# A change to a kernel

A Trainium2 kernel in Tile. Each change is traced through the code before it is run; then its result is given, and at the end why.

## The inputs

From the reference program:

~~~python
D_MODEL = 1024
BATCH = 1
SEQ = 256
DEPTH = 1
N_META = 16
CHUNK = 128
META_PAD = (-N_META) % CHUNK
RET_HEADS = 8
RET_DK = 64
RET_DV = 128
RET_QK_W = RET_HEADS * RET_DK
RET_V_W = RET_HEADS * RET_DV
MLA_HEADS = 8
MLA_Q_RANK = 384
MLA_KV_RANK = 256
MLA_NOPE = 64
MLA_ROPE = 32
MLA_DV = 64
MLA_QK = MLA_NOPE + MLA_ROPE
D_FF = ((-(-8 * D_MODEL // 3) + 255) // 256) * 256
ROPE_BASE = 10000.0
RMS_EPS = 1e-6
GN_EPS = 1e-5
SPLIT_SIZES = (RET_QK_W, RET_QK_W, RET_V_W, RET_V_W, MLA_Q_RANK, MLA_KV_RANK, MLA_ROPE, D_MODEL, D_MODEL)
SPLIT_IDX = tuple(int(s) for s in np.cumsum(SPLIT_SIZES)[:-1])
D_IN = int(sum(SPLIT_SIZES))
DEPTH_2 = 2
N_EVEN = (DEPTH_2 + 1) // 2
N_ODD = DEPTH_2 // 2
MIX_W = D_MODEL
A_WIDTH = MIX_W // 2
A_GROUPS = 8
A_GDIM = A_WIDTH // A_GROUPS
B_WIDTH = MIX_W // 2
B_HEADS = 8
B_HDIM = B_WIDTH // B_HEADS
QBLOCK = 128
C_HEADS = 4
C_V = MIX_W // C_HEADS
C_QK = C_V // 2
C_CHUNK = 128
CONV_W = 4
D_FF_2 = 4 * D_MODEL
EPS = 1e-6
def setup_inputs(seed=0):
    out = dict(first_inputs(seed))
    for name, value in second_inputs(seed + 1).items():
        if name != "x":
            out[name + "_2"] = value
    return out
def setup_inputs(seed=0):
    import zlib
    import numpy as np
    out = dict(_drawn_inputs(seed))
    spreads = {}
    factors = {'norm_mix_w': 2.985,
     'ret_gn_w': 6.405,
     'mla_q_norm_w': 8.0,
     'mla_kv_norm_w': 8.0,
     'norm_ffn_w': 3.245,
     'sg_ln_g_2': 3.972,
     'sg_ln_b_2': 8.0,
     'sb_q_norm_g_2': 5.48,
     'sb_k_norm_g_2': 5.459,
     'od_conv_b_2': 8.0,
     'od_i_b_2': 64.0,
     'od_out_norm_g_2': 3.643}
    for name, (base, spread) in spreads.items():
        noise = np.random.default_rng([zlib.crc32(name.encode()), seed]).standard_normal(out[name].shape)
        drawn = base * np.exp(spread * noise) if base else spread * noise
        out[name] = jnp.asarray(drawn.astype(out[name].dtype))
    for name, factor in factors.items():
        out[name] = (out[name] * factor).astype(out[name].dtype)
    return out
~~~

## The kernel

This version passes the check below. Parts that the changes do not touch are left out, as marked.

~~~python
import numpy as np
from contextlib import ExitStack
import concourse.bass as bass
import concourse.tile as tile
from concourse import mybir
F32 = mybir.dt.float32
F32R = mybir.dt.float32r
I32 = mybir.dt.int32
AF = mybir.ActivationFunctionType
ALU = mybir.AluOpType
AX = mybir.AxisListType
PSUM = bass.MemoryType.PSUM
D = 1024
T = 256
NM = 16
NA = T + NM
KT = [(0, 96), (96, 96), (192, 80)]
D_FF = 2816
BLK = 1024
_S = np.cumsum([0, 512, 512, 1024, 1024, 384, 256, 32, 1024, 1024])
RQ, RK, RV, RG, CQ, CKV, KR, GRET, GMLA = [int(v) for v in _S[:-1]]
W_NAMES = ["w_in", "w_ret_out", "w_uq", "w_uk", "w_uv", "w_mla_out", "w_o", "w_ffn_gate", "w_ffn_up",
           "w_ffn_down", "ev_w_in_2", "ev_w_out_2", "mlp_w1_2", "mlp_w2_2", "od_w_in_2", "od_w_out_2"]
def _fm(name, layer, k0, nk, cols, group=2):
    out = []
    for g in range(0, len(cols), group):
        for kt in range(nk):
            for c in cols[g:g + group]:
                out.append((name, layer, k0 + kt * 128, c))
    return out
def _nat(name, layer, nk, c0, n):
    out = []
    for c in range(c0, c0 + n, 512):
        for kt in range(nk):
            out.append((name, layer, kt * 128, np.arange(c, c + 512)))
    return out
def _cols(c0, n):
    return [np.arange(c, c + 128) for c in range(c0, c0 + n, 128)]
def _uq_cols():
    nope = [np.concatenate([np.arange(h * 96, h * 96 + 64) for h in (2 * f, 2 * f + 1)]) for f in range(4)]
    rope = [np.concatenate([np.arange(h * 96 + 64, h * 96 + 96) for h in range(4 * f, 4 * f + 4)]) for f in range(2)]
    return nope + rope
def stream_plan():
    p = []
    p += _fm("w_in", 0, 0, 8, _cols(CKV, 256))
    p += [("w_in", 0, kt * 128, np.arange(KR, KR + 32)) for kt in range(8)]
    p += _fm("w_in", 0, 0, 8, _cols(CQ, 384), 3)
    p += _fm("w_in", 0, 0, 8, _cols(RK, 512), 1)
    p += _fm("w_in", 0, 0, 8, _cols(RQ, 512))
    p += _fm("w_in", 0, 0, 8, _cols(RV, 1024), 1)
    p += _fm("w_uk", 0, 0, 2, _cols(0, 512), 1)
    p += _nat("w_uv", 0, 2, 0, 512)
    p += _fm("w_uq", 0, 0, 3, _uq_cols())
    p += _nat("w_in", 0, 8, RG, 1024)
    p += _fm("w_in", 0, 0, 8, _cols(GRET, 1024))
    p += _fm("w_in", 0, 0, 8, _cols(GMLA, 1024))
    for g in range(4):
        p += _fm("w_ret_out", 0, 0, 8, _cols(g * 256, 256))
        p += _fm("w_mla_out", 0, 0, 4, _cols(g * 256, 256))
    p += _fm("w_o", 0, 0, 8, _cols(0, 1024))
    for f in range(22):
        for kt in range(8):
# ... lines 63 to 70 stand in the diff
    p += _fm("ev_w_out_2", 0, 512, 4, _cols(0, 1024))
    p += _fm("mlp_w1_2", 0, 0, 8, _cols(0, 4096))
    p += _fm("mlp_w2_2", 0, 0, 32, _cols(0, 1024))
    gates = np.full(64, -1)
    gates[0:4] = 3072 + np.arange(4)
    gates[32:36] = 3076 + np.arange(4)
    for h in range(4):
        p += _fm("od_w_in_2", 0, 0, 8, _cols(h * 128, 128) + _cols(512 + h * 128, 128))
        if h == 0:
            p += [("od_w_in_2", 0, kt * 128, gates) for kt in range(8)]
    p += _nat("od_w_in_2", 0, 8, 1024, 1024)
    p += _fm("od_w_in_2", 0, 0, 8, _cols(2048, 1024))
    p += _fm("od_w_out_2", 0, 0, 6, _cols(0, 1024), 8)
    p += _fm("od_w_out_2", 0, 768, 2, _cols(0, 1024))
    p += _fm("mlp_w1_2", 1, 0, 8, _cols(0, 4096))
    p += _fm("mlp_w2_2", 1, 0, 32, _cols(0, 768))
    p += _fm("mlp_w2_2", 1, 0, 32, _cols(768, 256), 1)
    return p
def place(plan):
    pos, offs = 0, []
    for _, _, _, cols in plan:
        w = len(cols)
        if pos // BLK != (pos + w - 1) // BLK:
            pos = (pos // BLK + 1) * BLK
        offs.append(pos)
        pos += w
    return offs, -(-pos // BLK)
PLAN = stream_plan()
OFFS, NBLK = place(PLAN)
def pack_weights(inp):
    out = np.zeros((128, NBLK * BLK), np.float32)
    for (name, layer, k0, cols), o in zip(PLAN, OFFS):
        w = inp[name][layer]
        if cols[0] >= 0 and cols[-1] - cols[0] == len(cols) - 1:
            out[:, o:o + len(cols)] = w[k0:k0 + 128, cols[0]:cols[-1] + 1]
        else:
            ok = np.nonzero(cols >= 0)[0]
            out[:, o + ok] = w[k0:k0 + 128, cols[ok]]
    return np.ascontiguousarray(out.reshape(128, NBLK, BLK).transpose(1, 0, 2))
VEC = [("g1", 8), ("gn", 8), ("qn", 3), ("kvn", 2), ("g2", 8), ("gf", 8), ("gm0", 8), ("gp0", 8), ("gm1", 8),
       ("gp1", 8), ("qg", 1), ("kg", 1), ("cw", 32), ("cb", 8), ("ib", 1), ("fb", 1), ("og", 8), ("df", 8), ("db", 8)]
VOFF, _o = {}, 0
for _n, _w in VEC:
    VOFF[_n] = (_o, _w)
    _o += _w
NVEC = _o
def _ft(v):
    return v.reshape(-1, 128).T
def pack_vec(i):
    rep = lambda v: np.broadcast_to(v[None], (128, v.shape[0]))
    d = {"g1": _ft(i["norm_mix_w"][0]), "gn": _ft(i["ret_gn_w"][0]), "qn": _ft(i["mla_q_norm_w"][0]),
         "kvn": _ft(i["mla_kv_norm_w"][0]), "g2": _ft(i["norm_ffn_w"][0]), "gf": _ft(i["norm_final_w"]),
         "gm0": _ft(i["mix_norm_g_2"][0]), "gp0": _ft(i["mlp_norm_g_2"][0]), "gm1": _ft(i["mix_norm_g_2"][1]),
         "gp1": _ft(i["mlp_norm_g_2"][1]), "qg": np.tile(i["sb_q_norm_g_2"][0], 2)[:, None],
         "kg": np.tile(i["sb_k_norm_g_2"][0], 2)[:, None],
         "cw": i["od_conv_w_2"][0].reshape(4, 8, 128).transpose(2, 1, 0).reshape(128, 32),
         "cb": _ft(i["od_conv_b_2"][0]), "ib": np.repeat(i["od_i_b_2"][0], 32)[:, None],
         "fb": np.repeat(i["od_f_b_2"][0], 32)[:, None], "og": _ft(i["od_out_norm_g_2"][0]),
         "df": rep(i["ret_decay_fwd"][0]), "db": rep(i["ret_decay_bwd"][0])}
    return np.ascontiguousarray(np.concatenate([d[n] for n, _ in VEC], 1))
def pack_even(i):
    w = i["sg_w_2"][0].transpose(2, 0, 1).reshape(128, 1024)
    b = np.repeat(i["sg_b_2"][0].reshape(4, 2, 1, 128), 64, 2).reshape(4, 128, 128).transpose(1, 0, 2).reshape(128, 512)
    g = np.broadcast_to(i["sg_ln_g_2"][0][None], (128, 512))
    c = np.broadcast_to(i["sg_ln_b_2"][0][None], (128, 512))
    return np.ascontiguousarray(np.concatenate([w, b, g, c], 1))
def constants():
    a = np.arange(128)
    k, m = a[:, None], a[None, :]
    eye = (k == m)
    rotm = np.zeros((128, 128))
    rotm[(m // 32 == k // 32) & (m % 32 < 16) & (k == m + 16)] = -1
    rotm[(m // 32 == k // 32) & (m % 32 >= 16) & (k == m - 16)] = 1
    negtri = -(k >= m).astype(np.float32)
    mask0 = np.concatenate([np.where(k >= m, -1e30, 0), np.zeros((128, 128))], 1)
    tri01 = (k <= m)
    h4 = np.arange(4)[None, :]
    sel4 = (k == 32 * h4)
    spi = (k == h4)
    spf = (k == 32 + h4)
# ... lines 151 to 176 left out
class K:
    def __init__(s, ctx, tc, ap, tap=None):
# ... lines 179 to 182 left out
        s.p_hl = E(tc.tile_pool(name="hl", bufs=4))
        s.p_slot = E(tc.tile_pool(name="slot", bufs=1))
# ... lines 185 to 199 left out
    def side(s, steps, every):
        s.steps += steps
        s.every = every
# ... lines 203 to 209 left out
    def drain(s):
        while s.steps:
            s.steps.pop(0)()
# ... lines 213 to 215 left out
    def v(s, n, i=0, k=1):
        o, _ = VOFF[n]
        return s.vec[:, o + i:o + i + k]
# ... lines 219 to 225 left out
    def slot(s, i, shape, dt=F32):
        n = 1
        for d in shape[1:]:
            n *= d
        return s.p_slot.tile(shape, dt, tag=f"s{i}", name=f"s{i}")
# ... lines 231 to 240 left out
    def take(s, name, width):
# ... lines 242 to 246 left out
        if o // BLK != s.blk:
# ... lines 248 to 251 left out
            s.H = s.p_hl.tile([128, BLK], F32R, tag="H", name="H")
            s.L = s.p_hl.tile([128, BLK], F32R, tag="L", name="L")
            n = 512 if s.blk < 2 else BLK
            for c in range(0, BLK, n):
                s.h_copy = nc.scalar.copy(s.H[:, c:c + n], raw[:, c:c + n])
                nc.vector.tensor_sub(s.L[:, c:c + n], raw[:, c:c + n], s.H[:, c:c + n].bitcast(F32))
        q = o % BLK
        return s.H[:, q:q + width], s.L[:, q:q + width]
# ... lines 260 to 269 left out
    def fm(s, names, nk, outs, H, L, width=128, starts=None, k0=0, last=True):
        for kt in range(k0, nk):
            for i, (n, o) in enumerate(zip(names, outs)):
                wh, wl = s.take(n, width)
                s.mm3(o, wh, wl, H(kt), L(kt), kt == 0 and (starts is None or starts[i]), last and kt == nk - 1)
                s.tick(width / 128.0)
    def fm2(s, name, nk, H, L, name2=None):
        p = s.pst().rearrange("p (f n) -> p f n", f=2)
        s.fm((name, name2 or name), nk, (p[:, 0], p[:, 1]), H, L, starts=(True, False))
        return p
    def nat(s, name, nk, H, L, rows, width=512):
        ps = [s.pst() for _ in rows]
        for kt in range(nk):
            wh, wl = s.take(name, width)
            for p, (t0, n) in zip(ps, rows):
                h, l = H(kt)[:, t0:t0 + n], L(kt)[:, t0:t0 + n]
# ... lines 286 to 289 left out
        return ps
# ... lines 291 to 293 left out
    def split_scaled(s, hi, lo, src, g):
        s.nc.scalar.activation(hi, src, AF.Copy, scale=g)
        s.nc.vector.scalar_tensor_tensor(lo, src, g, hi.bitcast(F32), ALU.mult, ALU.subtract)
    def rpow(s, out, ms, scale, eps, n):
        nc = s.nc
        t = s.sm(16, "rp")[:out.shape[0], :n]
        nc.vector.tensor_scalar(t, ms, scale, eps, ALU.mult, ALU.add)
# ... lines 301 to 334 left out
    TT = [(0, 128), (128, 128)]
    def new_ss(s):
        return s.wk(2 * T, "ss").rearrange("p (a n) -> p a n", a=2)
    def rstd(s):
# ... lines 339 to 344 left out
        s.side([a, lambda: s.bcast(rb, r, s.TT)], 4)
# ... lines 346 to 351 left out
    def mixer1(s):
# ... lines 353 to 380 left out
        H, L = s.U(0)
# ... lines 382 to 386 left out
        ps = [s.pst()[:, :NA], s.pst()[:, :NA]]
        s.fm(("w_in",) * 2, 8, ps, H, L)
        sq = s.slot(5, [128, 2, NA])
        for f in range(2):
            s.split_scaled(ckvH[:, f], ckvL[:, f], ps[f], s.v("kvn", f))
            nc.scalar.activation(sq[:, f], ps[f], AF.Square)
        nc.gpsimd.tensor_add(sq[:, 0], sq[:, 0], sq[:, 1])
        pkr = s.pst()[:32, :NA]
        s.fm(("w_in",), 8, (pkr,), H, L, 32)
# ... lines 396 to 399 left out
        with s.tc.issue_after(s.h_copy.ins):
            for q, k2 in ((sv, 4), (sg[:, 2:4], 6)):
                nc.scalar.activation(q, s.x[:, k2:k2 + 2], AF.Square)
# ... lines 403 to 452 left out
        s.side([factors, factors2, kv_factor, key_rope, kv_factor2], 6)
# ... lines 454 to 459 left out
        for f, z in enumerate((pq[:, 0], pq[:, 1], pq2)):
            s.split_scaled(cqH[:, f], cqL[:, f], z, s.v("qn", f))
            nc.scalar.activation(sqq[:, f], z, AF.Square)
# ... lines 463 to 476 left out
        s.side([q_factor], 6)
        rk = s.slot(7, [128, 4, NA])
        for f in range(4):
            p = s.pst()[:, :NA]
            s.fm(("w_in",), 8, (p,), H, L)
            sw = s.wk()[:, :NA]
            for b in range(0, 128, 32):
                nc.scalar.activation(sw[b ^ 32:(b ^ 32) + 32], p[b:b + 32], AF.Copy, scale=0.125)
# ... lines 485 to 493 left out
        def decay(g):
            Em = Ems[g] = s.slot(10 + g % 2, [128, 2, 448])
            for i in range(2):
                h = 2 * g + i
                w = s.wk(448, "sq")[:96]
                nc.scalar.activation(Em[:96, i], relp[:96], AF.Exp, scale=ee[:96, h:h + 1])
                nc.scalar.activation(w, relm[:96], AF.Exp, scale=ee[:96, 8 + h:9 + h])
                nc.gpsimd.tensor_mul(Em[:96, i], Em[:96, i], w)
        for g in range(2):
            ps = s.fm2("w_in", 8, Ht, Lt)
            sw = s.wk().rearrange("p (f n) -> p f n", f=2)
            for b in range(0, 128, 32):
                nc.scalar.copy(sw[b ^ 32:(b ^ 32) + 32], ps[b:b + 32])
            t1 = s.wk().rearrange("p (f n) -> p f n", f=2)
            nc.vector.tensor_mul(t1, ps, s.b2(cosr[:, NM:]))
# ... lines 509 to 550 left out
        def outs(g):
            def f():
# ... lines 553 to 562 left out
                for q in range(2):
                    for i in range(2):
                        nc.scalar.activation(jk, po[:, q, i], AF.Square, accum_out=vs[:, 2 * q + i:2 * q + i + 1])
# ... lines 566 to 574 left out
        for h in range(8):
            p = s.pst()[:, :NA]
            s.fm(("w_in",), 8, (p,), H, L)
# ... lines 578 to 580 left out
            s.side([center(g, i, vt)] + ([scores(g, 1), scores(g, 2), outs(g)] if i else [stack(g), scores(g, 0)]), 2)
# ... lines 582 to 590 left out
        ps = s.nat("w_uv", 2, cH, cL, KT)
        for j, (t0, n) in enumerate(KT):
            nc.scalar.activation(vm[j][:n], ps[j][:n], AF.Copy, scale=rk96[:n, j:j + 1])
        Qm = [s.slot(18, [96, 4, T]), s.slot(5, [96, 4, T])]
        cH, cL = (lambda kt: cqH[:, kt]), (lambda kt: cqL[:, kt])
        for g in range(2):
            ps = s.fm2("w_uq", 3, cH, cL)
            for e in range(2):
                nc.scalar.copy(Qm[g][0:64, e::2], ps[64 * e:64 * e + 64])
        ps = s.fm2("w_uq", 3, cH, cL)
        aq = s.wk().rearrange("p (f n) -> p f n", f=2)
        nc.scalar.copy(aq, ps)
# ... lines 603 to 615 left out
        def soft(h, q):
            def f():
# ... lines 618 to 624 left out
                nc.scalar.activation(P[:, :NA], p, AF.Exp, bias=mx[:, 1:2], scale=qs[:, q:q + 1], accum_out=mx[:, 2:3])
# ... lines 626 to 657 left out
        s.side(st, 4)
# ... lines 659 to 671 left out
        for hg in range(2):
            ps = s.nat("w_in", 8, Ht, Lt, s.TT)
            for q in range(2):
# ... lines 675 to 677 left out
                nc.scalar.activation(th, ps[q], AF.Tanh, scale=hr)
                nc.vector.scalar_tensor_tensor(th, th, 1.0, ps[q], ALU.add, ALU.mult)
# ... lines 680 to 686 left out
        for w in range(2):
            for g in range(4):
# ... lines 689 to 691 left out
                ps = s.fm2("w_in", 8, Ht, Lt)
                nc.vector.tensor_mul(z, ps, s.b2(rb[:, NM:]))
                nc.scalar.activation(z, z, AF.Tanh, scale=0.5)
                tg.append(z)
        s.drain()
# ... lines 697 to 702 left out
        for g in range(4):
            pr = s.fm2("w_ret_out", 8, y_h, y_l)
            a = s.wk(512, "e512").rearrange("p (f n) -> p f n", f=2)
            nc.vector.scalar_tensor_tensor(a, tg[g], 1.0, pr, ALU.add, ALU.mult)
            pm = s.fm2("w_mla_out", 4, m_h, m_l)
# ... lines 708 to 715 left out
    def residual(s, name, nk, H, L, scale, gain, final=False, ahead=0):
# ... lines 717 to 720 left out
        if ahead:
            pp = [s.pst().rearrange("p (f n) -> p f n", f=2) for _ in range(4)]
            s.fm((name,) * 8, ahead, [p[:, i] for p in pp for i in range(2)], H, L, starts=(True, False) * 4, last=False)
            s.drain()
        for g in range(4):
            if final and g == 3:
                for i in range(2):
                    p = s.pst()[:, :T]
                    s.fm((name,), nk, (p,), H, L)
# ... lines 730 to 734 left out
            s.fm((name, name), nk, (p[:, 0], p[:, 1]), H, L, starts=(True, False), k0=ahead)
            xs = s.x[:, 2 * g:2 * g + 2, NM:]
            if scale == 1.0:
                nc.vector.tensor_add(xs, p, xs)
            else:
                nc.vector.scalar_tensor_tensor(xs, p, scale, xs, ALU.mult, ALU.add)
            if final:
                nc.scalar.dma_start(out=s.ap["yT"][:, 2 * g:2 * g + 2], in_=xs)
            elif gain:
                for kt in (2 * g, 2 * g + 1):
                    s.u_tile(kt, s.v(gain, kt))
                s.stats(s.ss, 2 * g)
    def ffn1(s):
        nc = s.nc
        r, rb = s.rstd()
        H, L = s.U()
        hid = [s.slot(i, [128, 2, 2, T], F32R) for i in range(11)]
        for f in range(22):
            p = s.fm2("w_ffn_gate", 8, H, L, "w_ffn_up")
            z = s.wk().rearrange("p (f n) -> p f n", f=2)
            nc.vector.tensor_mul(z, p, s.b2(rb))
            th = s.wk(T, "w256")
            nc.scalar.activation(th, z[:, 0], AF.Tanh, scale=0.5)
            nc.vector.scalar_tensor_tensor(th, th, 1.0, z[:, 0], ALU.add, ALU.mult)
            nc.gpsimd.tensor_mul(th, th, z[:, 1])
            s.split(hid[f // 2][:, f % 2, 0], hid[f // 2][:, f % 2, 1], th)
        hH = lambda kt: hid[kt // 2][:, kt % 2, 0]
        hL = lambda kt: hid[kt // 2][:, kt % 2, 1]
        ggf = s.sm(8, "ggf")
        nc.vector.tensor_mul(ggf, s.v("gf", 0, 8), s.v("gm0", 0, 8))
        s.ss = s.new_ss()
        s.ss2 = s.new_ss()
        for g in range(4):
            p = s.fm2("w_ffn_down", 22, hH, hL)
            xs = s.x[:, 2 * g:2 * g + 2, NM:]
            nc.vector.scalar_tensor_tensor(xs, p, 0.5, xs, ALU.mult, ALU.add)
            for kt in (2 * g, 2 * g + 1):
                s.u_tile(kt, ggf[:, kt:kt + 1])
            s.stats(s.ss, 2 * g)
            for kt in (2 * g, 2 * g + 1):
                nc.scalar.activation(s.x[:, kt, NM:], s.x[:, kt, NM:], AF.Copy, scale=s.v("gf", kt))
            s.stats(s.ss2, 2 * g)
    def join_steps(s, rr, rrb, rr2):
        nc = s.nc
        rf = s.sm(2, "rf")
        rfb = s.wk(T, "rb")
        t = s.sm(2, "jt")
        def a():
            p = s.colsum([s.ss[:, 0]], s.TT)
            s.rpow(rf, p[:, 0:2], 1.0 / D, 1e-6, 2)
            p = s.colsum([s.ss2[:, 0]], s.TT)
            nc.vector.tensor_mul(t, rf, rf)
            nc.vector.scalar_tensor_tensor(t, p[:, 0:2], 1.0 / D, t, ALU.mult, ALU.mult)
            nc.vector.tensor_scalar_add(t, t, 1e-6)
            nc.gpsimd.tensor_tensor(rr, t, s.c("mhalf", 0, 2), ALU.pow)
            nc.vector.tensor_mul(rr, rr, rf)
            nc.vector.tensor_mul(rr2, rr, rr)
        def b():
            s.bcast(rrb, rr, s.TT)
            s.bcast(rfb, rf, s.TT)
        def c():
            for g in range(4):
                xs = s.x[:, 2 * g:2 * g + 2, NM:]
                nc.gpsimd.tensor_mul(xs, xs, s.b2(rfb))
        return [a, b, c]
    def even(s):
        nc, ap = s.nc, s.ap
        wcT = s.slot(0, [128, 8, 128])
        sgb = s.slot(1, [128, 4, 128])
        lng = s.slot(2, [128, 2, 512])
        nc.gpsimd.dma_start(out=wcT, in_=ap["even"][:, 0:1024].rearrange("p (g n) -> p g n", g=8))
        nc.gpsimd.dma_start(out=sgb, in_=ap["even"][:, 1024:1536].rearrange("p (g n) -> p g n", g=4))
        nc.gpsimd.dma_start(out=lng, in_=ap["even"][:, 1536:2560].rearrange("p (g n) -> p g n", g=2))
        H, L = s.U()
        rr = s.p_const.tile([128, 2], F32, name="rr")
        rrb = s.p_const.tile([128, T], F32, name="rrb")
        rr2 = s.sm(2, "rr2")
        qp = [s.slot(3, [128, 2, 2, T]), s.slot(4, [128, 2, 2, T])]
        for z in qp:
            for g in range(2):
                nc.gpsimd.memset(z[64:128, g, 0], 0.0)
                nc.gpsimd.memset(z[0:64, g, 1], 0.0)
# ... lines 817 to 823 stand in the diff
                pr = s.psd()
                for t in range(4):
                    s.mm(pr[32 * t:32 * t + 32, :T], s.c("selqk"), sqs[w][:, t], True, True)
                rows[w] = s.wk(T, "w256")
                nc.scalar.copy(rows[w], pr[:, :T])
            return f
        def head_factor(w):
            def f():
                pt = s.psd()[:, :T].rearrange("p (j t e) -> p j t e", j=2, t=4)
                for j in range(2):
                    s.transpose(pt[:, j].rearrange("p t e -> p (t e)"), rows[w][:, 128 * j:128 * j + 128])
                v = s.sm(16, "fv")
                for j in range(2):
                    nc.vector.tensor_scalar(v[:, 8 * j:8 * j + 8].rearrange("p (t e) -> p t e", t=4), pt[:, j, :, 0:2],
                                            rr2[:, j:j + 1], 1.0 / 64, ALU.mult, ALU.mult)
                nc.vector.tensor_scalar_add(v, v, 1e-6)
                fa = fac[w] = s.sm(16, "fa" + w)
                s.newton_rsqrt([(fa, v, s.sm(16, "ft"))])
                for j in range(2):
                    nc.vector.tensor_scalar(fa[:, 8 * j:8 * j + 8], fa[:, 8 * j:8 * j + 8], rr[:, j:j + 1],
                                            0.125 if w == "q" else 1.0, ALU.mult, ALU.mult)
            return f
        def q_scale(g):
            def f():
                fa = fac["q"]
                pb = s.psd().rearrange("p (f n) -> p f n", f=2)
                for i in range(2):
                    t = 2 * g + i
                    for j in range(2):
                        for e in range(2):
                            col = fa[:, 8 * j + 2 * t + e:8 * j + 2 * t + e + 1]
                            s.mm(pb[64 * e:64 * e + 64, i, 128 * j:128 * j + 128], col.to_broadcast([128, 64]), s.c("eye"),
                                 True, True)
                for e in range(2):
                    r = slice(64 * e, 64 * e + 64)
                    nc.vector.tensor_mul(qp[g][r, :, e], qr[r, 2 * g:2 * g + 2], pb[r])
# ... lines 860 to 866 stand in the diff
                fk = fac["k"]
                Z = Zs[hp] = s.slot(14 + hp, [128, 2, 384])
                S = Ss[hp] = s.slot((8, 6)[hp % 2], [128, 2, 384])
                q = qp[hp // 2][:, hp % 2]
                p0 = s.psd().rearrange("p (h n) -> p h n", h=2)
                s.mm(p0, kT[:, hp, 0:128], q, True, True)
                p1 = s.psd()[:, :T].rearrange("p (h n) -> p h n", h=2)
                s.mm(p1, kT[:, hp, 128:256], q[:, :, 128:256], True, True)
                for i in range(2):
                    h = 2 * hp + i
                    nc.vector.scalar_tensor_tensor(Z[:, i, 0:256], p0[:, i], fk[:, h:h + 1], s.c("mask0"), ALU.mult, ALU.add)
                    nc.vector.scalar_tensor_tensor(Z[:, i, 256:384], p1[:, i], fk[:, 8 + h:9 + h], s.c("mask0", 0, 128),
                                                   ALU.mult, ALU.add)
                nc.scalar.activation(S, Z, AF.Abs)
                nc.scalar.activation(S, S, AF.Exp, scale=-1.0)
                nc.scalar.activation(S, S, AF.Ln, bias=s.c("one"))
                nc.vector.scalar_tensor_tensor(S, Z, 0.0, S, ALU.max, ALU.add)
            return f
        def st_suffix(hp):
            def f():
                Z, S = Zs[hp], Ss[hp]
                u0 = s.psd().rearrange("p (h n) -> p h n", h=2)
                s.mm(u0, s.c("negtri"), S[:, :, 0:256], True, False)
                s.mm(u0[:, :, 128:256], s.c("mone").to_broadcast([128, 128]), S[:, :, 256:384], False, True)
                u1 = s.psd()[:, :T].rearrange("p (h n) -> p h n", h=2)
                s.mm(u1, s.c("negtri"), S[:, :, 256:384], True, True)
                nc.vector.tensor_add(Z[:, :, 0:256], u0, Z[:, :, 0:256])
                nc.vector.tensor_add(Z[:, :, 256:384], u1, Z[:, :, 256:384])
                nc.scalar.activation(Z, Z, AF.Exp)
            return f
        def st_out(hp):
            def f():
                Z = Zs[hp]
                po = s.psd()[:, :T]
                for i in range(2):
                    h = 2 * hp + i
                    s.mm(po[64 * i:64 * i + 64], V[:, 0, 64 * h:64 * h + 64], Z[:, i, 0:256], True, False)
                for i in range(2):
                    h = 2 * hp + i
                    s.mm(po[64 * i:64 * i + 64, 128:256], V[:, 1, 64 * h:64 * h + 64], Z[:, i, 256:384], False, True)
                s.split(yH[1][:, hp], yL[1][:, hp], po)
            return f
        GC = 0.7978845608028654
        def gelu2(dst, z):
            w = s.wk(512, "w512")
            if len(z.shape) == 3:
                w = w.rearrange("p (f n) -> p f n", f=2)
            nc.scalar.activation(w, z, AF.Square)
            nc.vector.tensor_scalar(w, w, GC * 0.044715, GC, ALU.mult, ALU.add)
            nc.gpsimd.tensor_mul(w, w, z)
            nc.vector.tensor_scalar_max(w, w, -20.0)
            nc.scalar.activation(w, w, AF.Exp, scale=-2.0)
            nc.scalar.activation(w, w, AF.Ln, bias=s.c("one"))
            nc.scalar.activation(w, w, AF.Exp, scale=-1.0)
# ... lines 921 to 933 stand in the diff
            z = s.wk(512, "e512")
            nc.scalar.activation(z, ps[q], AF.Copy, scale=rr[:, q:q + 1])
            gelu2(z, z)
            st = s.sm(8, "ln")
            nc.vector.bn_stats(st[:, 0:6], z)
            mv = s.sm(2, "lnmv")
            nc.vector.bn_aggr(mv, st[:, 0:6])
            rs = s.sm(1, "lnr")
            s.rpow(rs, mv[:, 1:2], 1.0, 4e-6, 1)
# ... lines 943 to 948 stand in the diff
            z = s.wk(512, "e512").rearrange("p (f n) -> p f n", f=2)
            nc.vector.tensor_mul(z, ps, s.b2(rrb))
            gelu2(ug[:, 2 * g:2 * g + 2], z)
        def spatial(g):
            def f():
                pm = s.psd().rearrange("p (f n) -> p f n", f=2)
                for i in range(2):
                    t = 2 * g + i
                    for cch in range(2):
                        for e in range(2):
                            gg = 2 * t + e
                            s.mm(pm[64 * e:64 * e + 64, i, 128 * cch:128 * cch + 128], vg[:, cch, 64 * gg:64 * gg + 64],
                                 wcT[:, gg], True, True)
                mx = s.wk(512).rearrange("p (f c n) -> p f c n", f=2, c=2)
                bb = sgb[:, 2 * g:2 * g + 2].rearrange("p f (o n) -> p f o n", o=1).to_broadcast([128, 2, 2, 128])
                nc.vector.tensor_add(mx, pm.rearrange("p f (c n) -> p f c n", c=2), bb)
                mx3 = mx.rearrange("p f c n -> p f (c n)")
# ... lines 966 to 971 stand in the diff
            nc.scalar.activation(V[:, q], ps[q], AF.Copy, scale=rr[:, q:q + 1])
        s.side([st_out(i) for i in range(4)], 3)
        s.tap("ya", yH[0].bitcast(F32)); s.tap("yb", yH[1].bitcast(F32))
        y_h = lambda kt: yH[kt // 4][:, kt % 4]
        y_l = lambda kt: yL[kt // 4][:, kt % 4]
        s.residual("ev_w_out_2", 8, y_h, y_l, 1.0, "gp0", ahead=4)
    def mlp(s, gain, final=False):
        nc = s.nc
        r, rb = s.rstd()
        H, L = s.U()
        hid = [s.slot(i, [128, 2, 2, T], F32R) for i in range(16)]
        for g in range(16):
            p = s.fm2("mlp_w1_2", 8, H, L)
            z = s.wk().rearrange("p (f n) -> p f n", f=2)
            nc.vector.scalar_tensor_tensor(z, p, 0.0, s.b2(rb), ALU.max, ALU.mult)
            nc.scalar.activation(z, z, AF.Square)
            s.split(hid[g][:, 0], hid[g][:, 1], z)
        hH = lambda kt: hid[kt // 2][:, 0, kt % 2]
        hL = lambda kt: hid[kt // 2][:, 1, kt % 2]
        s.residual("mlp_w2_2", 32, hH, hL, 1.0, gain, final)
    def odd(s):
        nc = s.nc
        r, rb = s.rstd()
        H, L = s.U()
        qk = [s.slot(4, [128, 4, T]), s.slot(5, [128, 4, T])]
        sw = [s.slot(8, [128, 2, 384]), s.slot(9, [128, 2, 384])]
        nm = [s.slot(10, [128, 4, T]), s.slot(11, [128, 4, T])]
        wt = [s.slot(2, [128, 2, 384]), s.slot(3, [128, 2, 384])]
        gs = s.slot(0, [128, 4, T])
        gs2 = s.slot(1, [128, 4, T])
        fr, B, cc = gs[:, 1], gs[:, 2], gs[:, 3]
        M, em, f1, f2 = gs2[:, 0], gs2[:, 1], gs2[:, 2], gs2[:, 3]
        ccol = s.sm(16, "ccol")
        fcol = s.sm(8, "fcol")
        nc.gpsimd.memset(gs[64:128, 0], 0.0)
        nc.gpsimd.memset(f2, 0.0)
        def qk_head(h):
            ps = s.fm2("od_w_in_2", 8, H, L)
            a = s.wk(2 * 259).rearrange("p (f n) -> p f n", f=2)
            nc.gpsimd.memset(a[:, :, 0:3], 0.0)
            nc.vector.tensor_mul(a[:, :, 3:], ps, s.b2(rb))
            for i in range(2):
                f = h + 4 * i
                w = lambda t: s.v("cw", 4 * f + t)
                y, y1, y2 = s.wk(T, "w256"), s.wk(T, "cva"), s.wk(T, "cvb")
                nc.scalar.activation(y, a[:, i, 3:259], AF.Identity, bias=s.v("cb", f), scale=w(3))
                nc.gpsimd.tensor_scalar(y1, a[:, i, 0:T], w(0), None, ALU.mult)
                nc.gpsimd.tensor_scalar(y2, a[:, i, 1:T + 1], w(1), None, ALU.mult)
                nc.gpsimd.tensor_add(y1, y1, y2)
                nc.vector.scalar_tensor_tensor(y, a[:, i, 2:T + 2], w(2), y, ALU.mult, ALU.add)
                nc.vector.tensor_add(y, y, y1)
                th = s.wk(T, "w256")
                nc.scalar.activation(th, y, AF.Tanh, scale=0.5)
                nc.vector.scalar_tensor_tensor(qk[i][:, h], th, 1.0, y, ALU.add, ALU.mult)
        def gate_chain():
            pg = s.psd().rearrange("p (f n) -> p f n", f=2)
            for i, n in enumerate(("spi", "spf")):
                for h in range(4):
                    s.mm(pg[32 * h:32 * h + 32, i], s.c(n, h, h + 1).to_broadcast([128, 32]), gs[:, 0], True, True)
            nc.scalar.activation(fr, pg[:, 1], AF.Identity, bias=s.v("fb"))
            nc.scalar.activation(f1, fr, AF.Abs)
            nc.scalar.activation(f1, f1, AF.Exp, scale=-1.0)
            nc.scalar.activation(f1, f1, AF.Ln, bias=s.c("one"))
            nc.vector.scalar_tensor_tensor(f1, fr, 0.0, f1, ALU.min, ALU.subtract)
            nc.vector.tensor_tensor_scan(B, f1, f2, 0.0, ALU.add, ALU.add)
            nc.vector.scalar_tensor_tensor(cc, pg[:, 0], s.v("ib"), B, ALU.add, ALU.subtract)
            nc.vector.tensor_tensor_scan(M, cc, f2, 0.0, ALU.max, ALU.max)
            nc.vector.tensor_add(em, B, M)
            nc.scalar.activation(em, em, AF.Exp, scale=-1.0)
        def gate_cols():
            pc = s.psd()
            for j in range(2):
                s.mm(pc[:, 4 * j:4 * j + 4], cc[:, 128 * j:128 * j + 128], s.c("sel4"), True, True)
                s.mm(pc[:, 8 + 4 * j:12 + 4 * j], em[:, 128 * j:128 * j + 128], s.c("sel4"), True, True)
            nc.vector.tensor_copy(ccol, pc[:, 0:16])
            nc.vector.tensor_scalar_min(ccol[:, 8:16], ccol[:, 8:16], 1e17)
        def weights(h):
            def f():
                w = wt[h // 2][:, h % 2]
                pb = s.psd()[:, :T]
                s.mm(pb, s.c("sel4", h, h + 1).to_broadcast([128, 128]), M, True, True)
                nc.vector.tensor_scalar(w[:, 0:256], pb, ccol[:, h:h + 1], 0.0, ALU.subtract, ALU.max)
                nc.vector.tensor_scalar(w[:, 256:384], pb[:, 128:256], ccol[:, 4 + h:5 + h], 0.0, ALU.subtract, ALU.max)
                nc.scalar.activation(w, w, AF.Exp, scale=-1.0)
# ... lines 1056 to 1074 left out
        sqs = {}
        def num(h):
            def f():
                S = sw[h // 2][:, h % 2]
                pn = s.psd().rearrange("p (f n) -> p f n", f=2)
                for i in range(2):
                    d = 256 * h + 128 * i
                    s.mm(pn[:, i], V[0][:, d:d + 128], S[:, 0:256], True, False)
                    s.mm(pn[:, i, 128:256], V[1][:, d:d + 128], S[:, 256:384], False, True)
                sq = sqs[h] = s.wk(512).rearrange("p (f n) -> p f n", f=2)
                nc.scalar.activation(sq, pn, AF.Square)
                for i in range(2):
                    f = 2 * h + i
                    nc.scalar.activation(nm[f // 4][:, f % 4], pn[:, i], AF.Copy, scale=s.v("og", f))
            return f
        def num_ms(h):
            def f():
                o = slice(32 * h, 32 * h + 32)
                for i in range(2):
                    s.mm(pd[0][o, 1], ones32, sqs[h][:, i], i == 0, i == 1)
# ... lines 1095 to 1122 left out
        s.fm(("od_w_in_2",), 8, (p,), H, L, 64)
        nc.vector.tensor_mul(gs[0:64, 0], p, rb[:64])
        s.side([gate_chain, gate_cols] + [weights(h) for h in range(4)] + [scores(0)], 5)
# ... lines 1126 to 1128 left out
        V = [s.slot(6, [128, 1024]), s.slot(7, [128, 1024])]
        for cch in range(2):
            ps = s.nat("od_w_in_2", 8, H, L, s.TT)
            for q in range(2):
                nc.scalar.activation(V[q][:, 512 * cch:512 * cch + 512], ps[q], AF.Copy, scale=r[:, q:q + 1])
            s.drain()
            if cch == 0:
                s.side([num(0), num(1), num_ms(0), num_ms(1)], 4)
        s.side([num(2), num(3), num_ms(2), num_ms(3), factor_rows, factor], 2)
# ... lines 1138 to 1140 left out
        for g in range(4):
            ps = s.fm2("od_w_in_2", 8, H, L)
            k = 2 * (g % 2)
            z = og[g // 2][:, k:k + 2]
            nc.vector.tensor_mul(z, ps, s.b2(rb))
            nc.scalar.activation(z, z, AF.Tanh, scale=0.5)
            nc.vector.scalar_tensor_tensor(z, z, 1.0, nm[g // 2][:, k:k + 2], ALU.add, ALU.mult)
            s.steps.append(gated(g))
        s.drain()
# ... lines 1150 to 1152 left out
    def newton_rsqrt(s, parts, scale=1.0):
# ... lines 1154 to 1156 left out
        for i in range(3):
            c = scale if i == 2 else 1.0
# ... lines 1159 to 1166 left out
def body(ctx, tc, ap, tap=None, phases=PHASES):
    k = K(ctx, tc, ap, tap)
    k.mixer1()
    k.drain()
# ... lines 1171 to 1202 left out
~~~

## The check

Each version is built for the chip and then run in the instruction-level simulator with its race detector on. The run must end, and the outputs must be finite and agree with the reference within bounds. A version can fail by a data race, a semaphore race, a deadlock, NaN or inf, wrong values, a read of memory that it has not written, or a refusal by the build. The simulator fills memory that was never written with NaN and refuses most reads of bytes that still belong to an earlier tile. Tile gives a tile its slot at its first write; tiles of one tag take their slots in the order in which the code first writes them, while other ready work may be reordered; a deadlock over slots is found when the kernel is built.

## Change 1, to the kernel above

~~~diff
--- before.py
+++ after.py
@@ -63,8 +63,8 @@
             for w in ("w_ffn_gate", "w_ffn_up"):
                 p.append((w, 0, kt * 128, np.arange(f * 128, f * 128 + 128)))
     p += _fm("w_ffn_down", 0, 0, 22, _cols(0, 1024))
+    p += _nat("ev_w_in_2", 0, 8, 512, 512)
     p += _fm("ev_w_in_2", 0, 0, 8, _cols(1024, 1024))
-    p += _nat("ev_w_in_2", 0, 8, 512, 512)
     p += _fm("ev_w_in_2", 0, 0, 8, _cols(0, 512))
     p += _nat("ev_w_in_2", 0, 8, 2048, 512)
     p += _fm("ev_w_out_2", 0, 0, 4, _cols(0, 1024), 8)
@@ -817,7 +817,7 @@
         nc.gpsimd.tensor_tensor(wcT, wcT, s.c("tri01").rearrange("p (o n) -> p o n", o=1).to_broadcast([128, 8, 128]), ALU.mult)
         kT = s.slot(5, [128, 4, T])
         qr = s.slot(6, [128, 4, T])
-        sqs = {"q": s.slot(7, [128, 4, T]), "k": s.slot(8, [128, 4, T])}
+        sqs = {"q": s.slot(9, [128, 4, T]), "k": s.slot(8, [128, 4, T])}
         rows, fac, fpt = {}, {}, {}
         def head_sums(w):
             def f():
@@ -860,7 +860,6 @@
             return f
         yH = [s.slot(10, [128, 4, T], F32R), s.slot(11, [128, 4, T], F32R)]
         yL = [s.slot(12, [128, 4, T], F32R), s.slot(13, [128, 4, T], F32R)]
-        V = s.slot(9, [128, 2, 512])
         Zs, Ss, Us = {}, {}, {}
         def st_scores(hp):
             def f():
@@ -921,13 +920,6 @@
             nc.vector.scalar_tensor_tensor(dst, w, 2.0, z, ALU.mult, ALU.mult)
         s.side(s.join_steps(rr, rrb, rr2), 3)
         s.tc.keep_in_program_order(nc.scalar.preload_act_table_set("natural_log_exp_and_others"))
-        for w, dst, gname in (("q", qr, "qg"), ("k", kT, "kg")):
-            for g in range(2):
-                ps = s.fm2("ev_w_in_2", 8, H, L)
-                nc.scalar.activation(dst[:, 2 * g:2 * g + 2], ps, AF.Copy, scale=s.v(gname))
-                nc.scalar.activation(sqs[w][:, 2 * g:2 * g + 2], ps, AF.Square)
-            s.side([head_sums(w), head_factor(w)] + ([q_scale(0), q_scale(1)] if w == "q" else []), 4)
-        s.side([st_scores(0), st_scores(1), st_suffix(0), st_scores(2), st_suffix(1), st_scores(3), st_suffix(2)], 5)
         vg = s.slot(7, [128, 2, 512])
         ps = s.nat("ev_w_in_2", 8, H, L, s.TT)
         for q in range(2):
@@ -943,6 +935,13 @@
             nc.vector.tensor_scalar(z, z, mv[:, 0:1], rs, ALU.subtract, ALU.mult)
             nc.gpsimd.tensor_mul(z, z, lng[:, 0])
             nc.gpsimd.tensor_add(vg[:, q], z, lng[:, 1])
+        for w, dst, gname in (("q", qr, "qg"), ("k", kT, "kg")):
+            for g in range(2):
+                ps = s.fm2("ev_w_in_2", 8, H, L)
+                nc.scalar.activation(dst[:, 2 * g:2 * g + 2], ps, AF.Copy, scale=s.v(gname))
+                nc.scalar.activation(sqs[w][:, 2 * g:2 * g + 2], ps, AF.Square)
+            s.side([head_sums(w), head_factor(w)] + ([q_scale(0), q_scale(1)] if w == "q" else []), 4)
+        s.side([st_scores(0), st_scores(1), st_suffix(0), st_scores(2), st_suffix(1), st_scores(3), st_suffix(2)], 5)
         ug = s.slot(18, [128, 4, T])
         for g in range(2):
             ps = s.fm2("ev_w_in_2", 8, H, L)
@@ -966,6 +965,7 @@
                 nc.vector.scalar_tensor_tensor(mx3, mx3, 0.5, ug[:, 2 * g:2 * g + 2], ALU.mult, ALU.mult)
                 s.split(yH[0][:, 2 * g:2 * g + 2], yL[0][:, 2 * g:2 * g + 2], mx3)
             return f
+        V = s.slot(9, [128, 2, 512])
         s.side([st_suffix(3), spatial(0), spatial(1)], 8)
         ps = s.nat("ev_w_in_2", 8, H, L, s.TT)
         for q in range(2):
~~~

### Trace

1. Hunks in order:
   - Plan: the natural-layout piece of `ev_w_in_2` (columns 512–1023) moves ahead of columns 1024–2047.
   - `sqs["q"]` moves from tag s7 to s9.
   - The early `V = s.slot(9, ...)` is removed.
   - The q/k loop and its `side` calls are removed from before the `vg` block.
   - The same lines are inserted after the `vg` block, before `ug`.
   - `V` is created on s9 just before the last `nat`.

2. Does the stream still match consumption? The new plan is nat 512, fm 1024–2047, fm 0–511, nat 2048. The code takes `vg` by `nat`, q and k by four `fm2`, `ug` by two, then `V` by `nat`. These agree. For `place`, the pieces from w_in RG onward come to whole 1024 blocks, and `w_ffn_down` is 22·8·128 = 22528 = 22 blocks. The moved piece therefore starts at 0 mod 1024, and its eight 512-wide pieces fill four blocks with no padding. `NBLK` is unchanged, so layout closes.

3. Tag s9: `sqs["q"]` is written by `nc.scalar.activation(sqs[w]...AF.Square)` and read last in `head_sums("q")`. Could `V` be written first in code? `head_sums("q")` is the first of four steps queued after q at a period of 4, and the k loop then gives 2·8·2 = 32 ticks. `V` is written only after `ug` and another `nat`. Tag s9 closes.
   Tag s7 now holds only `vg` in this phase, read by `spatial`. Shapes are 128×1024 fp32 in every case.

4. `V` as a closure name: only `st_out` reads it, and those steps are queued after `V` is filled. That closes.

5. `rr` is now read by `nc.scalar.activation(z, ps[q], AF.Copy, scale=rr[:, q:q + 1])` straight after the first `nat`. It is written by join step `a`, due at a tick count of 3. The tick in `nat` is in the left-out lines 286–289. If it counts weight columns as `fm` does (`s.tick(width / 128.0)`, where the 32-wide piece counts 0.25), a 512-wide piece is 4 and a whole `nat` is 32. Then `a`, `b` and `c` all fall inside it. `rr` has its writer under that reading.

6. The removed ticks matter elsewhere, because steps are emitted only by ticks or `drain`. Before: after k the queue held `head_sums(k)`, `head_factor(k)` and seven `st_*` steps, nine in all at a period of 5, needing 45. They had `vg` (32) plus `ug` (32) = 64. Then three more at 8 needed 24 of the 32 in the `V` `nat`. `spatial` was thus emitted before `residual`.

7. After: only `ug` follows k, with 2·16 = 32 ticks. At 5 that emits six: `head_sums(k)`, `head_factor(k)`, scores 0, scores 1, suffix 0, scores 2. Left are suffix 1, scores 3, suffix 2. Then `s.side([st_suffix(3), spatial(0), spatial(1)], 8)` makes six, all at a period of 8. The `V` `nat` with 32 ticks emits four: suffix 1, scores 3, suffix 2, suffix 3. A carry of 2 does not reach a fifth. `spatial(0)` and `spatial(1)` remain, followed by four `st_out`.

8. Who needs `spatial(0)`? `s.residual("ev_w_out_2", ..., ahead=4)` first runs `s.fm((name,) * 8, ahead, ..., last=False)`, and `s.drain()` comes only after it. The printed order protects `yH[1]`, filled by `st_out`, but not `yH[0]`. At kt=0 the first `mm3` reads `y_h(0)` = `yH[0][:, 0]` and `yL[0][:, 0]`. Their only writer is `s.split(yH[0][:, 2 * g:2 * g + 2], ...)` in `spatial(0)`. The `mm3` call precedes its own `tick`, so no step can slip in before that read. Emitting the writer later gives no dependency that puts it ahead. The TensorE would read bytes this tile never received.

9. What could rescue it? A `nat` counting 64 would emit all six in the last `nat`. A tick that accumulates while the queue is empty, or a drain in lines 717–720, would also do so. Those lines are left out. The printed periods (24 of 32 and 45 of 64 before) fit a count of 32.

10. Remaining places: s8 and s6 for `S` still follow `head_sums(k)` and the `q_scale` steps in queue order. `gelu2` and bn operands move unchanged, VectorE and ScalarE read PSUM legally, and GpSimd touches only SBUF tiles there. The Trainium skill's PSUM page bars GpSimd from PSUM, and no moved GpSimd line names `ps`.

11. Weighing: stream order, tags and names close. The one fault followed through is the lost run of ticks, which leaves `spatial(0)` queued when `residual` reads `yH[0]`. It depends on the unprinted tick, so it is likely rather than certain. The forecast is a read of a tile not yet written.

Verdict before the run: it reads memory that it has not written, or goes out of bounds (chance of passing: 42 in 100).

### Result

The version read memory that it had not written, or went out of bounds.

~~~text
RuntimeError: Attempt to read data for sbuf tensor s10_5478 (id: 684) accessed memory that's potentially conflicting with
  - s10_3205 (line 230, 
~~~

## Trying a fix

Step 8 found it. `s10_5478` is `yH[0]`, on the tag s10 of `s.slot(10, ...)`; `s10_3205` is the earlier s10 tile, likely `hid[10]` of `ffn1`. Line 230 belongs to that older tile, and the message is cut there. `spatial(0)` must be emitted before `residual`.

~~~diff
--- before.py
+++ after.py
@@ -971,4 +971,5 @@
         for q in range(2):
             nc.scalar.activation(V[:, q], ps[q], AF.Copy, scale=rr[:, q:q + 1])
+        s.drain()
         s.side([st_out(i) for i in range(4)], 3)
         s.tap("ya", yH[0].bitcast(F32)); s.tap("yb", yH[1].bitcast(F32))
~~~

The drain pops whatever is still queued, both `spatial` steps included, in queue order before `residual` reads `yH[0]`, whatever the ticks count. It stands after the `V` copies, so the `nat` banks are already read, and the four `st_out` steps are queued as before. The main risk is a second fault hidden behind this one, such as a slot order changed by the earlier `vg` block; nothing printed shows one, so passing is likely. Chance of passing: 85 in 100.

The patched version passed the check.

The run passed and bears out the cause; the patched version was not run on a chip. The patch cures the fault: whatever the left-out tick count, the drain emits both `spatial` steps before `residual`. It gives up spreading whatever is still queued there among `residual`'s matmuls. That `s10_5478` is `yH[0]` and that `s10_3205` is likely `hid[10]` are inferences from the tag and the order of the code. Line 230 is the `return s.p_slot.tile(...)` of `slot`, which makes every slot tile, so it does not belong to the older tile alone. If a `nat` counts 32, a period of 5 instead of 8 in `s.side([st_suffix(3), spatial(0), spatial(1)], 8)` would also emit all six steps (30 of 32), but that would rest on the left-out tick and was not run.

## Why change 1 failed

The rule, from the code and the message: a queued step becomes instructions only when popped, so a read emitted earlier has no writer to wait for. Before the change, the ticks of the `vg` `nat` came after the `st_*` steps were queued, and that longer run emitted `spatial` in time. A chip would multiply stale bytes and give wrong values (not run).

The trace in hindsight. Steps 7 and 8 decided it. Step 8 holds: `residual` reads `yH[0]` before its own drain. Of step 7, the runs bear out that `spatial(0)` was still queued at that read; that exactly two steps were left over rests on the tick. Steps 5, 6, 7 and 9 rested on the left-out tick of `nat`, taken as 32; step 9 named that and the unseen lines of `residual` as possible rescues. The failure settles that nothing there emitted the writers in time, though the message prints neither the tick count nor the consuming instruction.

To carry over. When work is moved past a block whose ticks emit queued steps, recount ticks against steps times period up to the first reader of what those steps write. Where the count does not surely reach every writer, put a drain before that reader; one that stands after it does not help.
